# A change to a kernel

A Trainium2 kernel in Tile for eight cores. Each change is traced through the code before it is run; then its result is given, and at the end why.

## The inputs

From the reference program:

~~~python
D_MODEL = 1024
BATCH = 1
SEQ = 512
DEPTH = 1
GRID_W = 64
NA_HEADS = 8
NA_HEAD_DIM = 64
NA_WIN_H_MAX = 8
NA_WIN_W = 16
NA_WIDTH = NA_HEADS * NA_HEAD_DIM
MLA_HEADS = 8
MLA_Q_RANK = 384
MLA_KV_RANK = 256
MLA_NOPE_DIM = 64
MLA_ROPE_DIM = 32
MLA_V_DIM = 64
MLA_WIDTH = MLA_HEADS * MLA_V_DIM
ROPE_BASE = 10000.0
Q_BLOCK = 128
MIX_WIDTH = NA_WIDTH + MLA_WIDTH
IN_PROJ_WIDTH = 3 * NA_WIDTH + MLA_Q_RANK + MLA_KV_RANK + MLA_ROPE_DIM
PEER_HEADS = 8
PEER_N_KEYS = 128
PEER_N_EXPERTS = PEER_N_KEYS * PEER_N_KEYS
PEER_KEY_DIM = 256
PEER_TOPK = 16
PEER_CHUNK = 128
PLE_DIM = 256
DN_ALPHA = float((2 * DEPTH) ** 0.25)
DN_BETA = float((8 * DEPTH) ** -0.25)
LN_EPS = 1e-5
kernel_name = "hybrid_na_mla_peer_deepnorm_block"
_drawn_inputs = setup_float32
def setup_float32(seed: int = 0) -> dict:
    key = jax.random.key(0)
    ks = jax.random.split(key, 24)
    f32 = jnp.float32
    nrm = lambda k, shape, sc: jax.random.normal(k, shape, f32) * sc
    D = D_MODEL
    qd = MLA_NOPE_DIM + MLA_ROPE_DIM
    return {
        "x": nrm(ks[0], (BATCH, SEQ, D), 1.0),
        "p": nrm(ks[1], (DEPTH, BATCH, SEQ, PLE_DIM), 1.0),
        "emb_ln_g": 1.0 + nrm(ks[2], (D,), 0.02),
        "emb_ln_b": nrm(ks[3], (D,), 0.02),
        "w_in": nrm(ks[4], (DEPTH, D, IN_PROJ_WIDTH), D ** -0.5),
        "mla_q_norm_g": 1.0 + nrm(ks[5], (DEPTH, MLA_Q_RANK), 0.02),
        "mla_kv_norm_g": 1.0 + nrm(ks[6], (DEPTH, MLA_KV_RANK), 0.02),
        "w_uq": nrm(ks[7], (DEPTH, MLA_Q_RANK, MLA_HEADS * qd), MLA_Q_RANK ** -0.5),
        "w_ukv": nrm(ks[8], (DEPTH, MLA_KV_RANK, MLA_HEADS * (MLA_NOPE_DIM + MLA_V_DIM)), MLA_KV_RANK ** -0.5),
        "na_rpb": nrm(ks[9], (DEPTH, NA_HEADS, 2 * NA_WIN_H_MAX - 1, 2 * NA_WIN_W - 1), 0.5),
        "w_o": nrm(ks[10], (DEPTH, MIX_WIDTH, D), MIX_WIDTH ** -0.5 * DN_BETA),
        "ln1_g": 1.0 + nrm(ks[11], (DEPTH, D), 0.02),
        "ln1_b": nrm(ks[12], (DEPTH, D), 0.02),
        "peer_w_q": nrm(ks[13], (DEPTH, D, PEER_HEADS * PEER_KEY_DIM), D ** -0.5),
        "peer_sub_keys": nrm(ks[14], (DEPTH, 2, PEER_N_KEYS, PEER_KEY_DIM // 2), (PEER_KEY_DIM // 2) ** -0.5),
        "peer_u": nrm(ks[15], (DEPTH, PEER_N_EXPERTS, D), D ** -0.5),
        "peer_v": nrm(ks[16], (DEPTH, PEER_N_EXPERTS, D), DN_BETA * PEER_HEADS ** -0.5),
        "ple_w": nrm(ks[17], (DEPTH, PLE_DIM, D), PLE_DIM ** -0.5 * DN_BETA),
        "ple_gate_w": nrm(ks[18], (DEPTH, D, D), D ** -0.5),
        "ple_gate_b": nrm(ks[19], (DEPTH, D), 0.02),
        "ln2_g": 1.0 + nrm(ks[20], (DEPTH, D), 0.02),
        "ln2_b": nrm(ks[21], (DEPTH, D), 0.02),
    }
def setup_float32(seed=0):
    import zlib
    import numpy as np
    out = dict(_drawn_inputs(seed))
    spreads = {}
    factors = {'mla_q_norm_g': 8.0,
     'mla_kv_norm_g': 8.0,
     'ple_gate_b': 28.182,
     'ln2_g': 8.746,
     'ln2_b': 8.128,
     'na_rpb': 4.672}
    for name, (base, spread) in spreads.items():
        noise = np.random.default_rng([zlib.crc32(name.encode()), seed]).standard_normal(out[name].shape)
        drawn = base * np.exp(spread * noise) if base else spread * noise
        out[name] = __import__('jax').numpy.asarray(drawn.astype(out[name].dtype))
    for name, factor in factors.items():
        out[name] = (out[name] * factor).astype(out[name].dtype)
    return out
def setup_inputs():
    return {k: jnp.asarray(v).astype(jnp.bfloat16) for k, v in setup_float32(0).items()}
~~~

## The kernel

This version passes the check below.

~~~python
import ml_dtypes
import numpy as np
import concourse.bass as bass
import concourse.tile as tile
from concourse import mybir
from concourse.kernels.custom_comms.mesh import tile_mesh_allgather_device, tile_mesh_alltoall_device
BF = mybir.dt.bfloat16
HF = mybir.dt.float16
F32 = mybir.dt.float32
I32 = mybir.dt.int32
AF = mybir.ActivationFunctionType
ALU = mybir.AluOpType
AX = mybir.AxisListType
GROUPS = [list(range(8))]
ALL = ("core_a", "core_b", "hbm")
ALPHA = float(2 ** 0.25)
EPS = 1e-5
NEG = -1.0e30
AG = "R P F -> S P R F"
def input_shard_spec():
    return {
        "x": (None, ALL, None),
        "ple_w": (None, None, ALL),
        "ple_gate_w": (None, None, ALL),
        "ple_gate_b": (None, ALL),
        "na_rpb": (None, ALL, None, None),
        "w_uq": (None, None, ALL),
        "w_ukv": (None, None, ALL),
        "peer_w_q": (None, None, ALL),
        "peer_u": (None, ALL, None),
        "peer_v": (None, ALL, None),
    }
def _rope_tables():
    t = np.arange(512)
    row = (t // 64).astype(np.float32)
    col = (t % 64).astype(np.float32)
    inv = (10000.0 ** (-np.arange(0, 16, 2, dtype=np.float32) / 16)).astype(np.float32)
    ang = np.concatenate([row[:, None] * inv[None], col[:, None] * inv[None]], axis=-1)
    return np.cos(ang).astype(np.float32), np.sin(ang).astype(np.float32)
def _consts():
    cos, sin = _rope_tables()
    cexp = np.repeat(cos, 2, axis=1)
    sexp = np.repeat(sin, 2, axis=1)
    sexp[:, 0::2] *= -1.0
    scale = 96.0 ** -0.5
    cs = np.concatenate([np.full((64, 512), scale, np.float32), cexp.T * scale, sexp.T * scale], axis=0)
    krt = np.concatenate([cexp, sexp], axis=1)
    u = np.arange(16)
    j = np.arange(32)
    nmask = np.zeros((128, 3, 32), np.float32)
    for b, (c0, w) in enumerate(((0, 0), (16, 8), (48, 32))):
        st = np.clip(c0 + u - 8, 0, 48)
        ok = (w + j[None] >= st[:, None]) & (w + j[None] < st[:, None] + 16)
        nmask[:, b, :] = np.tile(np.where(ok, 0.0, NEG)[::-1], (8, 1))
    code = []
    for i in range(16):
        n = 16 if i == 0 else 8 if i == 1 else 5 if i < 4 else 3 if i < 8 else 1
        code += [i * 16 + j for j in range(n)]
    sel = np.zeros((8, 128, 64), np.float32)
    for c in range(8):
        sel[c, (c % 2) * 64 + np.arange(64), np.arange(64)] = 1.0
    return dict(
        sel=sel.reshape(1024, 64).astype(ml_dtypes.bfloat16),
        cs=np.ascontiguousarray(cs.astype(np.float16)),
        krt=np.ascontiguousarray(krt.astype(np.float32)),
        nmask=nmask.reshape(128, 96).copy(),
        pad=np.zeros((2, 16), np.float32).astype(ml_dtypes.bfloat16),
        code=np.broadcast_to(np.array(code, np.float32), (128, 54)).copy(),
    )
def kernel(tc, ins, outs):
    nc = tc.nc
    C = {k: nc.inline_tensor(v, name="cst_" + k) for k, v in _consts().items()}
    V, S, T, P, D = nc.vector, nc.scalar, nc.tensor, nc.gpsimd, nc.sync
    PS = bass.MemoryType.PSUM
    def allgather(out, in_, stream=None):
        tile_mesh_allgather_device(tc, out, in_, AG, replica_groups=GROUPS, stream=stream)
    def alltoall(out, in_):
        tile_mesh_alltoall_device(tc, out, in_, replica_groups=GROUPS)
    PE, DVE, ACT, SP = (mybir.EngineType.PE, mybir.EngineType.DVE, mybir.EngineType.Activation, mybir.EngineType.SP)
    with tc.manual_schedule(engines={PE, DVE, ACT, SP}):
        _body(tc, nc, ins, outs, C, V, S, T, P, D, PS, allgather, alltoall)
def _body(tc, nc, ins, outs, C, V, S, T, P, D, PS, allgather, alltoall):
    pers = tc.alloc_tile_pool(name="pers", bufs=1)
    rA = tc.alloc_tile_pool(name="rA", bufs=1)
    rB = tc.alloc_tile_pool(name="rB", bufs=1)
    rU = tc.alloc_tile_pool(name="rU", bufs=1)
    rC = tc.alloc_tile_pool(name="rC", bufs=1)
    dr = tc.alloc_tile_pool(name="dr", bufs=1, space=bass.MemoryType.DRAM)
    ps = tc.alloc_tile_pool(name="ps", bufs=2, space=PS)
    xo = pers.tile([128, 512], BF, name="xo")
    D.dma_start(out=xo[:], in_=ins["x"][0].rearrange("t (h c) -> h t c", h=2))
    wB = rC.tile([128, 8, 672], BF, name="wB")
    for g in range(2):
        D.dma_start(out=wB[:, 4 * g:4 * g + 4, :],
                    in_=ins["w_in"][0, 512 * g:512 * g + 512, 1536:2208].rearrange("(k p) c -> p k c", p=128))
    ident = pers.tile([128, 128], BF, name="ident")
    identh = pers.tile([128, 128], HF, name="identh")
    rident = rC.tile([128, 128], BF, name="rident")
    rpad = dr.tile([512], BF, name="rpad")
    prow = pers.tile([16, 128], BF, name="prow")
    prow2 = pers.tile([5, 128], BF, name="prow2")
    prow3 = pers.tile([17, 128], BF, name="prow3")
    gTp = pers.tile([128, 2, 8], BF, name="gTp")
    def load_rows(eng, dst, key, r0, n):
        src = ins[key]
        src = src[:] if len(src.shape) == 1 else src[0, :]
        eng.dma_start(out=dst[r0:r0 + n, :], in_=src.rearrange("(k p) -> k p", p=128))
    load_rows(S, prow, "emb_ln_g", 0, 8)
    load_rows(S, prow, "emb_ln_b", 8, 8)
    diag = pers.tile([128, 2, 128], BF, name="diag")
    P.iota(diag[:, 0], pattern=[[1, 128]], base=0, channel_multiplier=-1, allow_small_or_imprecise_dtypes=True)
    P.iota(diag[:, 1], pattern=[[1, 128]], base=-127, channel_multiplier=1, allow_small_or_imprecise_dtypes=True)
    S.dma_start(out=rpad[16:481].rearrange("(a c) -> a c", c=31), in_=ins["na_rpb"][0, 0, :, :])
    rp = rpad[:]
    S.dma_start(out=bass.AP(rp.tensor, rp.offset, [[481, 2], [1, 16]]), in_=C["pad"][:])
    load_rows(S, prow2, "mla_q_norm_g", 0, 3)
    load_rows(S, prow2, "mla_kv_norm_g", 3, 2)
    hot = pers.tile([128, 512], BF, name="hot")
    V.memset(hot[:], 1.0)
    mhalf = pers.tile([128, 1], F32, name="mhalf")
    V.memset(mhalf[:], -0.5)
    for o, i in ((ident, 0), (identh, 0), (rident, 1)):
        V.tensor_scalar(out=o[:], in0=diag[:, i], scalar1=0.0, scalar2=None, op0=ALU.is_equal)
    epst = pers.tile([128, 1], F32, name="epst")
    V.memset(epst[:], EPS)
    warm = pers.tile([128, 1], F32, name="warm")
    S.activation(warm[:], mhalf[:], AF.Square)
    pid = nc.sync.partition_id()
    wA = rC.tile([128, 8, 192], BF, name="wA")
    def load_wa(j):
        D.dma_start(out=wA[:, :, 64 * j:64 * j + 64],
                    in_=ins["w_in"][0].rearrange("(k p) c -> p k c", p=128)[:, :, bass.ds(pid * 64 + 512 * j, 64)])
    krt = pers.tile([128, 64], F32, name="krt")
    D.dma_start(out=krt[64:128, :], in_=C["krt"][bass.ds(pid * 64, 64), :])
    load_wa(0)
    load_wa(1)
    sel = pers.tile([128, 64], BF, name="sel")
    ones = pers.tile([1, 64], BF, name="ones")
    P.memset(ones[:], 1.0)
    kmask = pers.tile([128, 2], I32, name="kmask")
    P.memset(kmask[:, 0:1], -128)
    P.memset(kmask[:, 1:2], -256)
    kidx = pers.tile([128, 128], I32, name="kidx")
    P.iota(kidx[:], pattern=[[1, 128]], base=0, channel_multiplier=0)
    io16 = pers.tile([128, 16, 64], BF, name="io16")
    P.iota(io16[:], pattern=[[1, 16], [0, 64]], base=0, channel_multiplier=0, allow_small_or_imprecise_dtypes=True)
    io2 = pers.tile([128, 128, 2], BF, name="io2")
    P.iota(io2[:], pattern=[[1, 128], [0, 2]], base=0, channel_multiplier=0, allow_small_or_imprecise_dtypes=True)
    L, R = slice(0, 64), slice(64, 128)
    def ln_rows(src, nm, dt):
        m = len(src)
        st = pers.tile([128, 2 * m, 6], F32, name=nm + "st")
        for i in range(m):
            V.bn_stats(out=st[:, i, :], in_=src[i][:])
        V.tensor_copy(st[R, m:2 * m, :], st[L, 0:m, :])
        V.tensor_copy(st[L, m:2 * m, :], st[R, 0:m, :])
        mv = pers.tile([128, 2], F32, name=nm + "mv")
        V.bn_aggr(out=mv[:], in_=st[:])
        rs = pers.tile([128, 1], F32, name=nm + "rs")
        if m == 2:
            S.activation(rs[:], mv[:, 1:2], AF.Sqrt, bias=epst[:, 0:1])
            V.reciprocal(rs[:], rs[:])
        else:
            V.tensor_scalar(out=rs[:], in0=mv[:, 1:2], scalar1=EPS, scalar2=None, op0=ALU.add)
            P.tensor_tensor(out=rs[:], in0=rs[:], in1=mhalf[:], op=ALU.pow)
        y = pers.tile([128, 512], dt, name=nm + "y")
        if m == 2:
            nb = pers.tile([128, 1], F32, name=nm + "nb")
            V.tensor_scalar(out=nb[:], in0=mv[:, 0:1], scalar1=rs[:, 0:1], scalar2=-1.0, op0=ALU.mult, op1=ALU.mult)
        V.tensor_scalar(out=y[:, 0:512 // m], in0=src[0][:], scalar1=mv[:, 0:1], scalar2=rs[:, 0:1], op0=ALU.subtract, op1=ALU.mult)
        if m == 2:
            S.activation(y[:, 256:512], src[1][:], AF.Identity, scale=rs[:, 0:1], bias=nb[:, 0:1])
        return y
    def transpose_rows(cols, gcol, bcol, nm, dt):
        o = [pers.tile([128, 2, 2, 64], dt, name=nm + str(i)) for i in range(2)]
        pt = [ps.tile([128, 2, 2, 64], dt, name="tp") for _ in range(2)]
        for j in range(4):
            T.transpose(pt[j % 2][:, j // 2].rearrange("p h t -> p (h t)"), cols(j),
                        (ident if dt == BF else identh)[:])
        t1 = pers.tile([128, 2, 2, 64], F32, name="t1")
        for i in range(2):
            def col(c):
                return gT[:, c:c + 8].rearrange("p (h j) -> p j h", h=2)[:, 2 * i, :].unsqueeze(2).to_broadcast([128, 2, 64])
            V.tensor_tensor(out=t1[:, i], in0=pt[0][:, i], in1=col(gcol), op=ALU.mult)
            V.tensor_tensor(out=o[i][:, 0], in0=t1[:, i], in1=col(bcol), op=ALU.add)
            for h in range(2):
                k = 4 * h + 2 * i + 1
                S.activation(o[i][:, 1, h, :], pt[1][:, i, h, :], AF.Identity, scale=gT[:, gcol + k:gcol + k + 1],
                             bias=gT[:, bcol + k:bcol + k + 1])
        return o
    KS = (0, 1, 4, 5, 2, 3, 6, 7)
    def own(o, k):
        return o[(k % 4) // 2][:, k % 2, k // 4, :]
    def every(a, k, r0=0, r1=8):
        return a[(k % 4) // 2][:, r0:r1, 2 * (k % 2) + k // 4, :]
    def gather_halves(a, o):
        for i in range(2):
            allgather(a[i][:].rearrange("p r k t -> p r (k t)"), o[i][:].rearrange("p j h t -> p (j h t)"), (None, "half")[i])
    def heat(n, tag):
        wt = ps.tile([128, 512], F32, name=tag)
        for _ in range(n):
            T.matmul(wt[:], lhsT=hot[:, 0:128], rhs=hot[:], start=True, stop=True)
    heat(6, "ut")
    gT = pers.tile([128, 54], F32, name="gT")
    gps = ps.tile([128, 16], BF, name="tp")
    heat(5, "ut")
    T.transpose(gps[:], prow[:], ident[0:16, 0:16])
    y0 = ln_rows([xo], "e", HF)
    V.tensor_copy(gT[:, 0:16], gps[:])
    hTo = transpose_rows(lambda j: y0[:, 128 * j:128 * j + 128], 0, 8, "hTo", HF)
    heat(2, "ut")
    hTa = [rC.tile([128, 8, 4, 64], HF, name="hTa%d" % i) for i in range(2)]
    gather_halves(hTa, hTo)
    zq = ps.tile([64, 384], F32, name="mm")
    zk = ps.tile([128, 288], F32, name="mm")
    zk = zk[R, :]
    for k in range(8):
        T.matmul(zq[:], lhsT=own(hTo, k), rhs=wB[:, k, 0:384], start=(k == 0), stop=(k == 7))
        T.matmul(zk, lhsT=own(hTo, k), rhs=wB[:, k, 384:672], start=(k == 0), stop=(k == 7))
    wuq = rC.tile([128, 3, 128], BF, name="wuq")
    wukv = rC.tile([128, 2, 128], BF, name="wukv")
    cs = rC.tile([128, 512], HF, name="cs")
    wo = rC.tile([128, 8, 1024], BF, name="wo")
    def load_wo(hp, q):
        D.dma_start(out=wo[64 * hp:64 * hp + 64, 4 * q:4 * q + 4, :],
                    in_=ins["w_o"][0, 512 * hp + 256 * q:512 * hp + 256 * q + 256, :].rearrange("(r p) d -> p r d", p=64))
    crow = rC.tile([128, 384], HF, name="crow")
    P.memset(crow[R, 256:320], 0.0)
    QT = [rC.tile([128, 4, 8, 16], HF, name="QTn"), rC.tile([128, 512], HF, name="QTm")]
    KT = [rC.tile([128, 4, 8, 32], HF, name="KTn"), rC.tile([128, 512], HF, name="KTm")]
    Vn = rC.tile([128, 4, 2, 65], BF, name="Vn")
    Vr = rC.tile([128, 4, 65], BF, name="Vr")
    P.memset(QT[0][R], 0.0)
    P.memset(KT[0][R], 0.0)
    P.memset(Vn[:, :, :, 64:65], 1.0)
    P.memset(Vr[:, :, 64:65], 1.0)
    rn = pers.tile([128, 1], F32, name="rn")
    P.memset(rn[L, :], 1.0 / 384)
    P.memset(rn[R, :], 1.0 / 256)
    sq = rC.tile([128, 384], F32, name="sq")
    ss = pers.tile([128, 1], F32, name="ss")
    gps2 = ps.tile([128, 5], BF, name="tp")
    T.transpose(gps2[:], prow2[:], ident[0:5, 0:5])
    heat(4, "ut")
    S.activation(sq[R, 0:256], zk[:, 0:256], AF.Square, accum_out=ss[R, :])
    W = rC.tile([128, 265], BF, name="W")
    S.copy(wA[0:1, 0, 128:129], mhalf[0:1, :])
    S.activation(sq[L, :], zq[:], AF.Square, accum_out=ss[L, :])
    S.copy(gT[:, 32:37], gps2[:])
    rr = pers.tile([128, 1], F32, name="rr")
    krc = rC.tile([128, 32], F32, name="krc")
    krs = rC.tile([128, 32], F32, name="krs")
    V.tensor_scalar(out=rr[:], in0=ss[:], scalar1=rn[:, 0:1], scalar2=EPS, op0=ALU.mult, op1=ALU.add)
    load_wa(2)
    D.dma_start(out=W[:], in_=bass.AP(rp.tensor, rp.offset, [[31, 8], [1, 16], [1, 265]]))
    nmask = rC.tile([128, 3, 32], F32, name="nmask")
    D.dma_start(out=nmask[:], in_=C["nmask"][:].rearrange("p (b j) -> p b j", b=3))
    D.dma_start(out=wuq[:, :, 0:96], in_=ins["w_uq"][0].rearrange("(k p) c -> p k c", p=128))
    D.dma_start(out=wukv[:], in_=ins["w_ukv"][0].rearrange("(k p) c -> p k c", p=128))
    D.dma_start(out=cs[:], in_=C["cs"][:])
    codef = pers.tile([128, 54], F32, name="codef")
    D.dma_start(out=codef[:], in_=C["code"][:])
    load_rows(D, prow3, "ln1_g", 0, 8)
    load_rows(D, prow3, "ln1_b", 8, 8)
    load_rows(D, prow3, "ple_gate_b", 16, 1)
    for i, key in enumerate(("ln1_g", "ln1_b")):
        src = ins[key]
        src = src[:] if len(src.shape) == 1 else src[0, :]
        D.dma_start(out=gTp[:, i, :], in_=src.rearrange("(p k) -> p k", k=8))
    P.tensor_tensor(out=rr[:], in0=rr[:], in1=mhalf[:], op=ALU.pow)
    kr2 = zk[:, 256:288].rearrange("p (i two) -> p i two", two=2)
    ks2 = krs[R, :].rearrange("p (i two) -> p i two", two=2)
    sn2 = krt[R, 32:64].rearrange("p (i two) -> p i two", two=2)
    V.tensor_tensor(out=krc[R, :], in0=zk[:, 256:288], in1=krt[R, 0:32], op=ALU.mult)
    V.tensor_tensor(out=ks2[:, :, 0], in0=kr2[:, :, 1], in1=sn2[:, :, 0], op=ALU.mult)
    V.tensor_tensor(out=ks2[:, :, 1], in0=kr2[:, :, 0], in1=sn2[:, :, 1], op=ALU.mult)
    V.tensor_tensor(out=crow[R, 320:384].rearrange("p (a c) -> p a c", a=2), in0=krc[R, :].unsqueeze(1).to_broadcast([64, 2, 32]),
                    in1=krs[R, :].unsqueeze(1).to_broadcast([64, 2, 32]), op=ALU.add)
    V.tensor_scalar(out=crow[R, 0:256], in0=zk[:, 0:256], scalar1=rr[R, 0:1], scalar2=None, op0=ALU.mult)
    S.mul(crow[L, :], zq[:], rr[L, 0:1])
    qps = ps.tile([64, 512], F32, name="sc")
    kps = ps.tile([128, 512], F32, name="sc")
    def qk(ks):
        for k in ks:
            T.matmul(qps[:], lhsT=wA[:, k, 0:64], rhs=every(hTa, k), start=(k == 0), stop=(k == 7))
            T.matmul(kps[R, :], lhsT=wA[:, k, 64:128], rhs=every(hTa, k), start=(k == 0), stop=(k == 7))
    qk(KS[:4])
    ctp = [ps.tile([128, 2, 2, 64], HF, name="tp"), ps.tile([128, 2, 64], HF, name="tp")]
    for j in range(3):
        T.transpose(ctp[0][:, j].rearrange("p b t -> p (b t)") if j < 2 else ctp[1][:].rearrange("p b t -> p (b t)"),
                    crow[:, 128 * j:128 * j + 128], identh[:])
    cTo = rC.tile([128, 2, 3, 64], HF, name="cTo")
    tb = rC.tile([128, 3, 8, 32], BF, name="tb")
    wf = W[:]
    def bias(b):
        V.tensor_tensor(out=tb[:, b], in0=bass.AP(wf.tensor, wf.offset + 16 - 8 * b, [list(wf.ap[0]), [31, 8], [1, 32]]),
                        in1=nmask[:, b, :].unsqueeze(1).to_broadcast([128, 8, 32]), op=ALU.add)
    V.tensor_tensor(out=cTo[:, :, 0:2, :].rearrange("p b j t -> p j b t"), in0=ctp[0][:],
                    in1=gT[:, 32:38].rearrange("p (b j) -> p j b", b=2)[:, 0:2, :].unsqueeze(3).to_broadcast([128, 2, 2, 64]), op=ALU.mult)
    S.mul(cTo[:, 0, 2, :], ctp[1][:, 0, :], gT[:, 34:35])
    S.copy(cTo[:, 1, 2, :], ctp[1][:, 1, :])
    qk(KS[4:])
    vTn = rC.tile([128, 4, 4, 32], BF, name="vTn")
    S.mul(QT[0][L], qps[:].rearrange("p (r i u) -> p i r u", r=8, i=4), 0.125)
    kv = kps[R, :]
    def key_windows(i, eng):
        eng(KT[0][L, i:i + 2], bass.AP(kv.tensor, kv.offset + 12 * i, [list(kv.ap[0]), [8, 2], [64, 8], [1, 32]]))
    key_windows(0, V.tensor_copy)
    bias(0)
    key_windows(2, S.copy)
    bias(1)
    hTs = [rC.tile([128, 2, 2, 64], HF, name="hTs%d" % i) for i in range(2)]
    cTa = rC.tile([128, 8, 2, 3, 64], HF, name="cTa")
    allgather(cTa[:].rearrange("p r b j t -> p r (b j t)"), cTo[:].rearrange("p b j t -> p (b j t)"))
    for i in range(2):
        P.tensor_scalar(out=hTs[i][:], in0=hTo[i][:], scalar1=ALPHA, scalar2=None, op0=ALU.mult)
    V.memset(wo[0:1, 0, 0:1], 0.0)
    load_wo(0, 0)
    load_wo(0, 1)
    load_wo(1, 0)
    load_wo(1, 1)
    bc = {}
    def load_bc(key):
        bc[key] = pers.tile([64, 1024], BF, name="bc_" + key)
        src = ins[key]
        src = src[:].unsqueeze(0) if len(src.shape) == 1 else src[0:1, :]
        D.dma_start(out=bc[key][:], in_=src.to_broadcast([64, 1024]))
    def load_perm(dst, src):
        D.dma_start(out=dst[:], in_=src.rearrange("(p k) c -> p k c", k=8))
    uT = rB.tile([128, 8, 2048], BF, name="uT", offset=0)
    uview = ins["peer_u"][0].rearrange("(e p) d -> p e d", p=128)
    un = []
    def load_u(g):
        ut = rA.tile([128, 2, 1024], BF, name="un%d" % g, offset=4096 * g)
        D.dma_start(out=ut[:], in_=uview[:, 2 * g:2 * g + 2, :])
        un.append(ut)
    def load_ub(g, ut=None):
        if ut is None:
            ut = rA.tile([128, 8, 256], BF, name="un%d" % g, offset=4096 * g)
        for i in range(4):
            D.dma_start(out=ut[32 * i:32 * i + 32],
                        in_=ins["peer_u"][0, 256 * g:256 * g + 256, 256 * i:256 * i + 256].rearrange("(m r) f -> r m f", r=32))
        un.append(ut)
    skr = pers.tile([128, 2, 128], BF, name="skr")
    D.dma_start(out=skr[:], in_=ins["peer_sub_keys"][0].rearrange("a k d -> k a d"))
    for g in range(2):
        load_u(g)
    po = pers.tile([128, 4, 256], BF, name="po")
    asum = rC.tile([128, 8], F32, name="asum")
    negm = rC.tile([128, 8], F32, name="negm")
    arow = rC.tile([128, 8, 64], BF, name="arow")
    aT = rC.tile([128, 512], BF, name="aT")
    ov = {}
    ptt = {}
    dg = {}
    BIA = (0, 1, 1, 2)
    def score(n):
        i = n % 4
        sp = ps.tile([128, 256 if n < 4 else 512], F32, name="ut" if n == 2 else "sc")
        if n < 4:
            T.matmul(sp[:], lhsT=QT[0][:, i].rearrange("p r u -> p (r u)"), rhs=KT[0][:, i].rearrange("p r j -> p (r j)"), start=True, stop=False)
            T.matmul(sp[:], lhsT=rident[:], rhs=tb[:, BIA[i]].rearrange("p r j -> p (r j)"), start=False, stop=True)
        else:
            T.matmul(sp[:], lhsT=QT[1][:, 128 * i:128 * i + 128], rhs=KT[1][:], start=True, stop=True)
        V.tensor_reduce(out=negm[:, n:n + 1], in_=sp[:], axis=AX.X, op=ALU.max, negate=True)
    def diag_max(n):
        dg[n] = rC.tile([128, 128], BF, name="dg", bufs=4)
        V.tensor_scalar(out=dg[n][:], in0=ident[:], scalar1=negm[:, n:n + 1], scalar2=None, op0=ALU.mult)
    def probs(n):
        i = n % 4
        w = 2 if n < 4 else 4
        st = ps.tile([128, w, 128], F32, name=("tp", "ut")[n % 2])
        for kt in range(w):
            if n < 4:
                T.matmul(st[:, kt, :], lhsT=KT[0][:, i, 4 * kt:4 * kt + 4].rearrange("p r j -> p (r j)"), rhs=QT[0][:, i].rearrange("p r u -> p (r u)"), start=True, stop=False)
                T.matmul(st[:, kt, :], lhsT=tb[:, BIA[i], 4 * kt:4 * kt + 4].rearrange("p r j -> p (r j)"), rhs=rident[:], start=False, stop=False)
            else:
                T.matmul(st[:, kt, :], lhsT=KT[1][:, 128 * kt:128 * kt + 128], rhs=QT[1][:, 128 * i:128 * i + 128], start=True, stop=False)
            T.matmul(st[:, kt, :], lhsT=hot[:, 0:128], rhs=dg[n][:], start=False, stop=True)
        ptt[n] = rC.tile([128, 4, 128], BF, name="PT", bufs=3)
        S.activation(ptt[n][:, 0:w, :], st[:], AF.Exp)
    def vrows_na():
        vp = ps.tile([128, 4, 2, 64], BF, name="tp")
        for i in range(4):
            T.transpose(vp[:, i].rearrange("p k d -> p (k d)"), vTn[:, i].rearrange("p r c -> p (r c)"), ident[:])
        S.copy(Vn[:, :, :, 0:64], vp[:])
    def pv(n):
        hd, i = (0, n) if n < 4 else (n // 2, n % 2)
        if i == 0:
            ov[hd] = ps.tile([128, 4 if n < 4 else 2, 65], F32, name="mm")
        w = 2 if n < 4 else 4
        for kt in range(w):
            T.matmul(ov[hd][:, i, :], lhsT=ptt[n][:, kt, :], rhs=(Vn[:, i, kt, :] if n < 4 else Vr[:, kt, :]),
                     start=(kt == 0), stop=(kt == w - 1))
    def norm(n0, n1):
        o = ov[n0 // 2]
        V.reciprocal(asum[:, n0:n1], o[:, :, 64])
        V.tensor_tensor(out=arow[:, n0:n1, :], in0=o[:, :, 0:64],
                        in1=asum[:, n0:n1].unsqueeze(2).to_broadcast([128, n1 - n0, 64]), op=ALU.mult)
    def out_na():
        ap = ps.tile([64, 4, 128], BF, name="tp")
        for i in range(4):
            T.transpose(ap[:, i, :], arow[:, i, :], ident[:])
        S.copy(aT[L, :].rearrange("p (r i u) -> p i r u", r=8, i=4), ap[:].rearrange("p i (r u) -> p i r u", r=8))
    def out_mla(n0, n1, eng):
        ap = ps.tile([128, n1 - n0, 128], BF, name="tp")
        for n in range(n0, n1):
            T.transpose(ap[R, n - n0, :], arow[:, n, :], ident[:])
        eng(aT[R, 128 * (n0 - 4):128 * (n1 - 4)], ap[R].rearrange("p i q -> p (i q)"))
    qkm = []
    def mla_mm():
        qm = ps.tile([128, 512], F32, name="mm")
        for k in range(3):
            T.matmul(qm[:], lhsT=wuq[:, k, :], rhs=cTa[:, :, 0, k, :], start=(k == 0), stop=(k == 2))
        km = ps.tile([64, 512], F32, name="mm")
        for k in range(2):
            T.matmul(km[:], lhsT=wukv[:, k, 0:64], rhs=cTa[:, :, 1, k, :], start=(k == 0), stop=(k == 1))
        qkm.extend((qm, km))
    def mla_key():
        S.copy(KT[1][L, :], qkm[1][:])
    def mla_evac():
        qm, km = qkm
        V.tensor_copy(KT[1][R, :].rearrange("p (r t) -> p r t", r=8), cTa[R, :, 1, 2, :])
        V.tensor_tensor(out=QT[1][:], in0=qm[:], in1=cs[:], op=ALU.mult)
    def vrows_mla():
        vp = ps.tile([128, 4, 64], F32, name="mm")
        for kt in range(4):
            for k in range(2):
                for b in range(2):
                    T.matmul(vp[64 * b:64 * b + 64, kt, :], lhsT=cTa[:, 2 * kt + b, 1, k, :], rhs=wukv[:, k, 64:128], start=(k == 0), stop=(k == 1))
        S.copy(Vr[:, :, 0:64], vp[:])
    sw = wuq[:, :, 96:128].rearrange("p k (i two) -> p k i two", two=2)
    so = wuq[:, :, 64:96].rearrange("p k (i two) -> p k i two", two=2)
    def utrans(e, eng):
        up = ps.tile([128, 8, 128], BF, name=("sc" if e % 4 in (0, 1) else "ut"))
        for k in range(8):
            T.transpose(up[:, k, :], un[e // 2][:, e % 2, :].rearrange("p (q k) -> p k q", k=8)[:, k], ident[:])
        def evac(eng, ks=slice(0, 8)):
            if eng == 0:
                V.tensor_copy(uT[:, ks, 128 * e:128 * e + 128], up[:, ks])
            else:
                S.copy(uT[:, ks, 128 * e:128 * e + 128], up[:, ks])
        if eng is None:
            return evac
        evac(eng)
    def vtrans(e):
        src = un[e // 2][:, 4 * (e % 2):4 * (e % 2) + 4, :]
        V.transpose(out=uT[:, :, 128 * e:128 * e + 128].rearrange("p k (m r) -> p m k r", r=32),
                    in_=src.rearrange("p m (r k) -> p m k r", r=32))
    vn = ps.tile([128, 256], F32, name="mm")
    def vn_mm(ks):
        for k in ks:
            for h in range(2):
                T.matmul(vn[64 * h:64 * h + 64, :], lhsT=wA[:, k, 128:192], rhs=every(hTa, k, 4 * h, 4 * h + 4), start=(k == 0), stop=(k == 7))
    V.tensor_copy(sw[:, :, :, 0], so[:, :, :, 1])
    V.tensor_copy(sw[:, :, :, 1], so[:, :, :, 0])
    vn_mm(KS)
    score(0)
    diag_max(0)
    bias(2)
    vv = vn[:]
    for i in range(2):
        S.copy(vTn[:, 2 * i:2 * i + 2], bass.AP(vv.tensor, vv.offset + 24 * i, [list(vv.ap[0]), [8, 2], [64, 4], [1, 32]]))
    score(1)
    diag_max(1)
    score(2)
    vrows_na()
    probs(0)
    diag_max(2)
    mla_mm()
    mla_evac()
    mla_key()
    score(3)
    diag_max(3)
    probs(1)
    score(4)
    diag_max(4)
    score(5)
    vrows_mla()
    pv(0)
    diag_max(5)
    probs(2)
    pv(1)
    score(6)
    probs(4)
    diag_max(6)
    probs(3)
    pv(2)
    score(7)
    diag_max(7)
    probs(5)
    pv(3)
    norm(0, 4)
    probs(6)
    pv(4)
    probs(7)
    pv(5)
    norm(4, 6)
    out_na()
    pv(6)
    pv(7)
    mx = [None, None]
    def alt(a, n):
        return a.rearrange("p (q n c) -> p n q c", n=2, c=4)[:, n]
    def residual(c):
        mx[c] = ps.tile([128, 256], F32, name="mm")
        for j in range(4):
            for n in range(2):
                T.matmul(mx[c][64 * n:64 * n + 64, 64 * j:64 * j + 64], lhsT=own(hTs, 4 * c + j), rhs=alt(identh[:], n),
                         start=(j == 0), stop=False)
    residual(0)
    out_mla(4, 6, S.copy)
    gps3 = ps.tile([128, 17], BF, name="sc")
    T.transpose(gps3[:], prow3[:], ident[0:17, 0:17])
    S.copy(gT[:, 38:54], gps3[:, 0:16])
    S.copy(gT[:, 16:32], gTp[:].rearrange("p a k -> p (a k)"))
    S.mul(gT[:, 37:38], gps3[:, 16:17], 0.5)
    skp = ps.tile([128, 2, 128], BF, name="sc")
    for a in range(2):
        T.transpose(skp[:, a, :], skr[:, a, :], ident[:])
    skT = pers.tile([128, 2, 128], BF, name="skT")
    S.copy(skT[:], skp[:])
    norm(6, 8)
    out_mla(6, 8, V.tensor_copy)
    residual(1)
    ev0 = utrans(0, None)
    un2 = rA.tile([128, 2, 1024], BF, name="un2", offset=4096 * 2)
    V.memset(un2[0:1, 0, 0:1], 0.0)
    ev0(0)
    wq = pers.tile([128, 8, 256], BF, name="wq")
    aR = rC.tile([128, 8, 64], BF, name="aR")
    alltoall(aR[:], aT[:].rearrange("p (s t) -> p s t", s=8))
    D.dma_start(out=un2[:], in_=uview[:, 4:6, :])
    un.append(un2)
    load_u(3)
    D.dma_start(out=po[:], in_=ins["p"][0, 0, :, :].rearrange("(i p) c -> p i c", p=128))
    load_perm(wq, ins["peer_w_q"][0])
    plw = pers.tile([128, 2, 128], BF, name="plw")
    D.dma_start(out=plw[:], in_=ins["ple_w"][0].rearrange("(k p) c -> p k c", p=128))
    utrans(1, 1)
    for c in range(2):
        for r in range(8):
            for n in range(2):
                T.matmul(mx[c][64 * n:64 * n + 64, :], lhsT=aR[:, r, :], rhs=alt(wo[:, r, 512 * c:512 * c + 512], n),
                         start=False, stop=(r == 7))
    S.activation(warm[:], epst[:], AF.Sqrt)
    ev2 = utrans(2, None)
    ev2(1, slice(0, 3))
    ev3 = utrans(3, None)
    ev4 = utrans(4, None)
    ev5 = utrans(5, None)
    y1 = ln_rows(mx, "l1", BF)
    ev3(0)
    ev2(1, slice(3, 8))
    h1To = transpose_rows(lambda j: y1[:].rearrange("p (q j) -> p j q", j=4)[:, j], 16, 24, "h1To", BF)
    ev4(0)
    ev5(0)
    h1Ta = [pers.tile([128, 8, 4, 64], BF, name="h1Ta%d" % i) for i in range(2)]
    gather_halves(h1Ta, h1To)
    un4 = rA.tile([128, 8, 256], BF, name="un4", offset=4096 * 4)
    P.tensor_copy(un4[0:1, 0, 0:1], h1Ta[0][0:1, 0, 0, 0:1])
    load_ub(4, un4)
    load_ub(5)
    load_ub(6)
    load_ub(7)
    gw = rU.tile([128, 8, 128], BF, name="gw", offset=0)
    ystd = pers.tile([64, 1024], BF, name="ystd")
    for n, blk in enumerate((L, R)):
        P.tensor_copy(alt(ystd[:], n), y1[blk].rearrange("p (q c) -> p q c", c=4))
    load_perm(gw, ins["ple_gate_w"][0])
    D.dma_start(out=sel[:], in_=C["sel"][bass.ds(pid * 128, 128), :])
    codei = pers.tile([128, 54], I32, name="codei")
    V.tensor_copy(codei[:], codef[:])
    ev6 = utrans(6, None)
    ppp = ps.tile([128, 2, 512], BF, name="tp")
    for a in range(2):
        for i in range(4):
            T.transpose(ppp[:, a, 128 * i:128 * i + 128], po[:, i, 128 * a:128 * a + 128], ident[:])
    pT = pers.tile([128, 2, 512], BF, name="pT")
    S.mul(pT[:], ppp[:], 0.5)
    ev6(1)
    utrans(7, 0)
    hp1 = ps.tile([128, 8, 64], BF, name="tp")
    for c in range(8):
        T.transpose(hp1[:, c, :], ystd[:, 128 * c:128 * c + 128], ident[0:64, 0:64])
    pp = ps.tile([128, 512], F32, name="tp")
    for k in range(2):
        T.matmul(pp[:], lhsT=plw[:, k, :], rhs=pT[:, k, :], start=(k == 0), stop=(k == 1))
    ple = pers.tile([128, 512], F32, name="ple")
    S.copy(ple[:], pp[:])
    h1c = pers.tile([128, 8, 64], BF, name="h1c")
    S.copy(h1c[:], hp1[:])
    qT = pers.tile([128, 2, 512], BF, name="qT")
    Sm = pers.tile([128, 4, 2, 128], F32, name="Sm")
    qps = [ps.tile([128, 512], F32, name="mm") for _ in range(2)]
    for ks in (KS[:4], KS[4:]):
        for a in range(2):
            for k in ks:
                T.matmul(qps[a][:], lhsT=wq[:, k, 128 * a:128 * a + 128], rhs=every(h1Ta, k), start=(k == 0), stop=(k == 7))
            if ks[-1] == 7:
                S.copy(qT[:, a, :], qps[a][:])
    vtrans(8)
    vtrans(9)
    vtrans(10)
    def ustream():
        for e in range(16):
            hp = ps.tile([128, 512], F32, name=("sc", "mm")[e % 2])
            for k in KS:
                T.matmul(hp[:], lhsT=uT[:, k, 128 * e:128 * e + 128], rhs=every(h1Ta, k), start=(k == 0), stop=(k == 7))
                if k == 7:
                    S.activation(Hs[:, e, :], hp[:], AF.Gelu)
                yield
    us = ustream()
    def umm(n):
        for _ in range(n):
            next(us, None)
    umm(3)
    for b in range(2):
        if b == 1:
            vtrans(11)
        sp = ps.tile([128, 2, 2, 128], F32, name=("mm", "tp")[b])
        for i in range(2):
            for a in range(2):
                T.matmul(sp[:, i, a, :], lhsT=qT[:, a, 256 * b + 128 * i:256 * b + 128 * i + 128], rhs=skT[:, a, :], start=True, stop=True)
        V.scalar_tensor_tensor(out=Sm[:, 2 * b:2 * b + 2].rearrange("p s a k -> p (s a) k").bitcast(I32),
                               in0=sp[:].rearrange("p s a k -> p (s a) k").bitcast(I32), scalar=kmask[:, 0:1],
                               in1=kidx[:].unsqueeze(1).to_broadcast([128, 4, 128]), op0=ALU.bitwise_and, op1=ALU.bitwise_or)
    rC.release()
    rD = tc.alloc_tile_pool(name="rD", bufs=1)
    vts = []
    for g in range(8):
        vg = rA.tile([128, 2, 1024], BF, name="vt%d" % g, offset=4096 * g)
        if g == 0:
            V.memset(vg[0:1, 0, 0:1], 0.0)
        D.dma_start(out=vg[:], in_=ins["peer_v"][0].rearrange("(e p) d -> p e d", p=128)[:, 2 * g:2 * g + 2, :])
        vts.append(vg)
    bs = []
    for key in ("ln2_g", "ln2_b"):
        load_bc(key)
        bt = rD.tile([128, 256], BF, name="bs_" + key)
        for j in range(4):
            D.dma_start(out=bt[32 * j:32 * j + 32, :], in_=ins[key][0:1, 256 * j:256 * j + 256].to_broadcast([32, 256]))
        bs.append(bt)
    def vw(e, d):
        return vts[e // 2][:, e % 2, 128 * d:128 * d + 128]
    Hs = rD.tile([128, 16, 512], BF, name="Hs")
    umm(27)
    V1 = rD.tile([128, 4, 2, 16], F32, name="V1")
    for s in range(4):
        for a in range(2):
            V.max(out=V1[:, s, a, 0:8], in_=Sm[:, s, a, :])
        for a in range(2):
            V.match_replace(out=Sm[:, s, a, :], in_to_replace=V1[:, s, a, 0:8], in_values=Sm[:, s, a, :], imm_value=NEG)
        for a in range(2):
            V.max(out=V1[:, s, a, 8:16], in_=Sm[:, s, a, :])
    cand = rD.tile([128, 4, 54], F32, name="cand")
    off = 0
    for i0, ni, nj in ((0, 1, 16), (1, 1, 8), (2, 2, 5), (4, 4, 3), (8, 8, 1)):
        V.tensor_tensor(out=cand[:, :, off:off + ni * nj].rearrange("p s (i j) -> p s i j", j=nj),
                        in0=V1[:, :, 0, i0:i0 + ni].unsqueeze(3).to_broadcast([128, 4, ni, nj]),
                        in1=V1[:, :, 1, 0:nj].unsqueeze(2).to_broadcast([128, 4, ni, nj]), op=ALU.add)
        off += ni * nj
    V.scalar_tensor_tensor(out=cand[:].bitcast(I32), in0=cand[:].bitcast(I32), scalar=kmask[:, 1:2],
                           in1=codei[:].unsqueeze(1).to_broadcast([128, 4, 54]), op0=ALU.bitwise_and, op1=ALU.bitwise_or)
    CV = rD.tile([128, 4, 16], F32, name="CV")
    for s in range(4):
        V.max(out=CV[:, s, 0:8], in_=cand[:, s, :])
    for s in range(4):
        V.match_replace(out=cand[:, s, :], in_to_replace=CV[:, s, 0:8], in_values=cand[:, s, :], imm_value=NEG)
    for s in range(4):
        V.max(out=CV[:, s, 8:16], in_=cand[:, s, :])
    EG = rD.tile([128, 4, 2, 3, 16], BF, name="EG")
    ex = rD.tile([128, 4, 16], F32, name="ex")
    V.tensor_tensor(out=ex[:], in0=CV[:], in1=CV[:, :, 0:1].to_broadcast([128, 4, 16]), op=ALU.subtract)
    S.activation(ex[:], ex[:], AF.Exp)
    umm(8)
    gp = ps.tile([128, 512], F32, name="tp")
    for k in KS:
        T.matmul(gp[:], lhsT=gw[:, k, :], rhs=every(h1Ta, k), start=(k == 0), stop=(k == 7))
    th = pers.tile([128, 512], F32, name="th", tag="r1")
    r2 = pers.tile([128, 8, 64], HF, name="r2")
    S.activation(th[:], gp[:], AF.Tanh, scale=0.5, bias=gT[:, 37:38])
    gl = rD.tile([128, 512], HF, name="gl")
    P.tensor_tensor(out=th[:], in0=th[:], in1=ple[:], op=ALU.mult)
    P.tensor_tensor(out=gl[:], in0=th[:], in1=ple[:], op=ALU.add)
    ki = rD.tile([128, 128], I32, name="ki")
    V.tensor_scalar(out=ki[:], in0=V1[:].rearrange("p s a i -> p (s a i)").bitcast(I32), scalar1=127, scalar2=None, op0=ALU.bitwise_and)
    kb = rD.tile([128, 4, 2, 16], BF, name="kb")
    V.tensor_copy(kb[:].rearrange("p s a i -> p (s a i)"), ki[:])
    ab = rD.tile([128, 2, 64], I32, name="ab")
    cvi = CV[:].rearrange("p s k -> p (s k)").bitcast(I32)
    V.tensor_scalar(out=ab[:, 0, :], in0=cvi, scalar1=4, scalar2=15, op0=ALU.logical_shift_right, op1=ALU.bitwise_and)
    V.tensor_scalar(out=ab[:, 1, :], in0=cvi, scalar1=15, scalar2=None, op0=ALU.bitwise_and)
    abb = rD.tile([128, 2, 64], BF, name="abb")
    V.tensor_copy(abb[:], ab[:])
    es = rD.tile([128, 4], F32, name="es")
    for a in range(2):
        oh = rD.tile([128, 16, 64], BF, name="oh")
        V.tensor_tensor(out=oh[:], in0=abb[:, a, :].unsqueeze(1).to_broadcast([128, 16, 64]), in1=io16[:], op=ALU.is_equal)
        V.tensor_tensor(out=oh[:].rearrange("p i (s k) -> p s i k", s=4), in0=oh[:].rearrange("p i (s k) -> p s i k", s=4),
                        in1=kb[:, :, a, :].unsqueeze(3).to_broadcast([128, 4, 16, 16]), op=ALU.mult)
        for w in (8, 4, 2):
            V.tensor_tensor(out=oh[:, 0:w, :], in0=oh[:, 0:w, :], in1=oh[:, w:2 * w, :], op=ALU.add)
        V.tensor_tensor(out=EG[:, :, :, a, :], in0=oh[:, 0, :].rearrange("p (s k) -> p s k", s=4).unsqueeze(2).to_broadcast([128, 4, 2, 16]),
                        in1=oh[:, 1, :].rearrange("p (s k) -> p s k", s=4).unsqueeze(2).to_broadcast([128, 4, 2, 16]), op=ALU.add)
        if a == 0:
            V.tensor_reduce(out=es[:], in_=ex[:], axis=AX.X, op=ALU.add)
            V.reciprocal(es[:], es[:])
            for u in range(2):
                V.tensor_tensor(out=EG[:, :, u, 2, :], in0=ex[:], in1=es[:].unsqueeze(2).to_broadcast([128, 4, 16]), op=ALU.mult)
    er = rD.tile([128, 8, 48], BF, name="er")
    alltoall(er[:], EG[:].rearrange("p s u a r -> p (s u) (a r)"))
    vtrans(12)
    gr = rD.tile([128, 8, 64], HF, name="gr")
    alltoall(gr[:], gl[:].rearrange("p (r t) -> p r t", r=8))
    erc = rD.tile([128, 3, 8, 16], BF, name="erc")
    V.tensor_copy(erc[:], er[:].rearrange("p h (a r) -> p a h r", a=3))
    vtrans(13)
    umm(35)
    ep = ps.tile([128, 3, 64], F32, name="tp")
    for a in range(3):
        T.matmul(ep[:, a, :], lhsT=erc[:, a, :, :].rearrange("p h r -> p (h r)"), rhs=sel[:], start=True, stop=True)
    eT = rD.tile([128, 3, 64], BF, name="eT")
    V.tensor_copy(eT[:], ep[:])
    TA = 32
    TB2 = 64 - TA
    gsp = [rD.tile([128, 128, TA], BF, name="gsa"), rD.tile([128, 128, TB2], BF, name="gsb")]
    grp = [rU.tile([128, 8, 16, TA], BF, name="gra", offset=0), rU.tile([128, 8, 16, TB2], BF, name="grb", offset=256 * TA)]
    def gsend(h):
        alltoall(grp[h][:].rearrange("p r e t -> p r (e t)"), gsp[h][:].rearrange("p (s e) t -> p s (e t)", s=8))
    for ch in range(8):
        E1 = rD.tile([128, 4, 128, 2], BF, name="E1", bufs=3)
        E2 = rD.tile([128, 4, 128, 2], BF, name="E2", bufs=3)
        def tok(a):
            return eT[:, a, 8 * ch:8 * ch + 8].rearrange("p (c t) -> p c t", t=2).unsqueeze(2).to_broadcast([128, 4, 128, 2])
        iob = io2[:].unsqueeze(1).to_broadcast([128, 4, 128, 2])
        V.tensor_tensor(out=E2[:], in0=iob, in1=tok(1), op=ALU.is_equal)
        V.tensor_tensor(out=E1[:], in0=iob, in1=tok(0), op=ALU.is_equal)
        (P if ch in (4, 6) else V).tensor_tensor(out=E2[:], in0=E2[:], in1=tok(2), op=ALU.mult)
        if ch in (0, 1):
            vtrans(14 + ch)
        umm((12, 9, 9, 7, 7, 4, 4, 2)[ch])
        for b in range(2):
            gp = ps.tile([128, 4, 128], F32, name="ut")
            for t in range(4):
                tt = 4 * b + t
                T.matmul(gp[:, t, :], lhsT=E2[:, tt // 2, :, tt % 2], rhs=E1[:, tt // 2, :, tt % 2], start=True, stop=True)
            h, t0 = (0, 8 * ch + 4 * b) if ch < TA // 8 else (1, 8 * ch + 4 * b - TA)
            S.copy(gsp[h][:, :, t0:t0 + 4].rearrange("p e t -> p t e"), gp[:])
        if ch in (TA // 8 - 1, 7):
            gsend(ch // 7)
    umm(200)
    for h, (t0, n) in enumerate(((0, TA), (TA, TB2))):
        for e in range(16):
            hv = Hs[:, e, :].rearrange("p (r t) -> p r t", r=8)[:, :, t0:t0 + n]
            V.tensor_tensor(out=hv, in0=hv, in1=grp[h][:, :, e, :], op=ALU.mult)
        if h == 0:
            h1t = rD.tile([128, 8, 64], F32, name="h1t")
            V.tensor_tensor(out=h1t[:], in0=h1c[:], in1=gT[:, 38:46].unsqueeze(2).to_broadcast([128, 8, 64]), op=ALU.mult)
            V.tensor_tensor(out=h1t[:], in0=h1t[:], in1=gT[:, 46:54].unsqueeze(2).to_broadcast([128, 8, 64]), op=ALU.add)
            V.scalar_tensor_tensor(out=r2[:], in0=h1t[:], scalar=ALPHA, in1=gr[:], op0=ALU.mult, op1=ALU.add)
    def hs(e, t0, n):
        return Hs[:, e, :].rearrange("p (r t) -> p r t", r=8)[:, :, t0:t0 + n]
    def exch(nm, nd, n, off):
        a = rB.tile([128, 8, nd, n], BF, name="ys" + nm, offset=off)
        b = rB.tile([128, 8, nd, n], BF, name="yv" + nm, offset=off + 16 * nd * n)
        return a, b
    def send(y):
        alltoall(y[1][:].rearrange("p r d t -> p r (d t)"), y[0][:].rearrange("p r d t -> p r (d t)"))
    ya = [exch("a0", 4, TA, 0), exch("a1", 4, TA, 128 * TA)]
    yb = [exch("b0", 4, TB2, 256 * TA), exch("b1", 3, TB2, 256 * TA + 128 * TB2),
          exch("b2", 1, TB2, 256 * TA + 224 * TB2)]
    S.activation(warm[:], epst[:], AF.Sqrt)
    yp = [ps.tile([128, 8, TA], F32, name=nm) for nm in ("sc", "sc", "ut", "ut")]
    for e in range(16):
        for d in range(4):
            T.matmul(yp[d][:], lhsT=vw(e, d), rhs=hs(e, 0, TA), start=(e == 0), stop=(e == 15))
    for d in range(4):
        (V.tensor_copy if d % 2 == 0 else S.copy)(ya[0][0][:, :, d, :], yp[d][:])
    send(ya[0])
    for d in range(4):
        yq = ps.tile([128, 8, TA], F32, name=("mm", "tp")[d % 2])
        for e in range(16):
            T.matmul(yq[:], lhsT=vw(e, 4 + d), rhs=hs(e, 0, TA), start=(e == 0), stop=(e == 15))
        (V.tensor_copy if d % 2 == 0 else S.copy)(ya[1][0][:, :, d, :], yq[:])
    send(ya[1])
    def part_b(d0, between=None):
        for d in (d0, d0 + 1):
            yq = ps.tile([128, 8, TB2], F32, name="sc")
            for e in range(16):
                T.matmul(yq[:], lhsT=vw(e, d), rhs=hs(e, TA, TB2), start=(e == 0), stop=(e == 15))
            i = (0, 0, 0, 0, 1, 1, 1, 2)[d]
            S.copy(yb[i][0][:, :, d - (0, 4, 7)[i], :], yq[:])
            if d in (3, 6, 7):
                send(yb[i])
            if d == d0 and between is not None:
                between()
    def halve(y, nd, n):
        red = rD.tile([128, 7 * nd * n], HF, name="red", tag="gsa")
        def part(w, o):
            return red[:, o * nd * n:(o + w) * nd * n].rearrange("p (r d t) -> p r d t", r=w, d=nd)
        t4, t2, t1 = part(4, 0), part(2, 4), part(1, 6)
        V.tensor_tensor(out=t4, in0=y[:, 0:4], in1=y[:, 4:8], op=ALU.add)
        V.tensor_tensor(out=t2, in0=t4[:, 0:2], in1=t4[:, 2:4], op=ALU.add)
        return t2, t1
    def sums4(y, h, t0, n):
        t = rD.tile([128, 4, n], HF, name="ts%d" % n, bufs=2)
        t2, t1 = halve(y, 4, n)
        V.tensor_tensor(out=t1, in0=t2[:, 0:1], in1=t2[:, 1:2], op=ALU.add)
        V.tensor_tensor(out=t[:], in0=t1[:, 0], in1=r2[:, 4 * h:4 * h + 4, t0:t0 + n], op=ALU.add)
        return t
    def rows(t, n, tag):
        fp = ps.tile([n, 4, 128], F32, name=tag)
        for d in range(4):
            T.matmul(fp[:, d, :], lhsT=t[:, d, :], rhs=identh[:], start=True, stop=True)
        return fp
    def ln2_stat(fp, st, h):
        V.bn_stats(out=st[:, h, :], in_=fp[:].rearrange("p d c -> p (d c)"))
    def ln2(fps, st, n, nm):
        mv = pers.tile([n, 2], F32, name="mv" + nm)
        V.bn_aggr(out=mv[:], in_=st[:])
        rs = pers.tile([n, 1], F32, name="rs" + nm)
        V.tensor_scalar(out=rs[:], in0=mv[:, 1:2], scalar1=EPS, scalar2=None, op0=ALU.add)
        P.tensor_tensor(out=rs[:], in0=rs[:], in1=mhalf[0:n, :], op=ALU.pow)
        c = rB.tile([n, 1024], F32, name="c" + nm, offset=(20480 if nm == "a" else 24576))
        y = pers.tile([n, 1024], BF, name="y" + nm, tag="ly" if nm == "a" else "lz")
        for h in range(2):
            V.scalar_tensor_tensor(out=c[:, 512 * h:512 * h + 512], in0=fps[h][:].rearrange("p d c -> p (d c)"), scalar=mv[:, 0:1],
                                   in1=bc["ln2_g"][0:n, 512 * h:512 * h + 512], op0=ALU.subtract, op1=ALU.mult)
        V.scalar_tensor_tensor(out=y[:], in0=c[:], scalar=rs[:, 0:1], in1=bc["ln2_b"][0:n, :], op0=ALU.mult, op1=ALU.add)
        return y
    orow = outs[0][0].rearrange("(r t) d -> t r d", r=8)
    sta = pers.tile([TA, 2, 6], F32, name="sta")
    stb = pers.tile([128, 5, 6], F32, name="stb")
    ta0 = sums4(ya[0][1], 0, 0, TA)
    fa = [rows(ta0, TA, "tp")]
    ln2_stat(fa[0], sta, 0)
    part_b(0)
    ta1 = sums4(ya[1][1], 1, 0, TA)
    def second_rows():
        fa.append(rows(ta1, TA, "tp"))
        ln2_stat(fa[1], sta, 1)
    part_b(2, second_rows)
    oy = ln2(fa, sta, TA, "a")
    fina = rU.tile([TA, 8, 1024], BF, name="fina", offset=0)
    allgather(fina[:], oy[:])
    D.dma_start(out=orow[0:TA], in_=fina[:])
    part_b(4)
    fb = ps.tile([128, 2, 128], F32, name="ut")
    def rows_b(t2, d0, n):
        for d in range(n):
            j, c = divmod(d0 + d, 2)
            dst = fb[32 * j:32 * j + 32, c, :]
            T.matmul(dst, lhsT=r2[:, d0 + d, TA:64], rhs=identh[:], start=True, stop=False)
            for i in range(2):
                T.matmul(dst, lhsT=t2[:, i, d, :], rhs=identh[:], start=False, stop=(i == 1))
    def stat_b(j, n):
        blk = slice(32 * j, 32 * j + 32 * n)
        V.bn_stats(out=stb[blk, 0, :], in_=fb[blk].rearrange("p d c -> p (d c)"))
    def stat_copy(src, n, dst, slot):
        V.tensor_copy(stb[32 * dst:32 * dst + 32 * n, slot, :], stb[32 * src:32 * src + 32 * n, 0, :])
    t2, _ = halve(yb[0][1], 4, TB2)
    part_b(6, lambda: rows_b(t2, 0, 4))
    stat_b(0, 2)
    stat_copy(0, 2, 2, 1)
    stat_copy(0, 1, 1, 1)
    stat_copy(1, 1, 0, 1)
    stat_copy(0, 1, 3, 2)
    stat_copy(1, 1, 2, 2)
    B3 = slice(96, 128)
    t2b, _ = halve(yb[1][1], 3, TB2)
    rows_b(t2b, 4, 3)
    stat_b(2, 1)
    V.bn_stats(out=stb[B3, 0, :], in_=fb[B3, 0, :])
    for j, slot in ((0, 2), (1, 2), (3, 3)):
        stat_copy(2, 1, j, slot)
    for j in range(3):
        stat_copy(3, 1, j, 3)
    t2c, _ = halve(yb[2][1], 1, TB2)
    rows_b(t2c, 7, 1)
    V.bn_stats(out=stb[B3, 4, :], in_=fb[B3, 1, :])
    for j in range(3):
        V.tensor_copy(stb[32 * j:32 * j + 32, 4, :], stb[B3, 4, :])
    mvb = pers.tile([128, 2], F32, name="mvb")
    V.bn_aggr(out=mvb[:], in_=stb[:])
    rsb = pers.tile([128, 1], F32, name="rsb")
    S.activation(rsb[:], mvb[:, 1:2], AF.Sqrt, bias=epst[:, 0:1])
    cb = rB.tile([128, 256], F32, name="cb", offset=24576)
    oz = pers.tile([128, 256], BF, name="oz")
    V.scalar_tensor_tensor(out=cb[:], in0=fb[:].rearrange("p d c -> p (d c)"), scalar=mvb[:, 0:1], in1=bs[0][:],
                           op0=ALU.subtract, op1=ALU.mult)
    V.reciprocal(rsb[:], rsb[:])
    V.scalar_tensor_tensor(out=oz[:], in0=cb[:], scalar=rsb[:, 0:1], in1=bs[1][:], op0=ALU.mult, op1=ALU.add)
    finb = [rD.tile([64, 8, 256], BF, name="finb", tag="Hs"), rB.tile([128, 8, 256], BF, name="finc", offset=26624)]
    for i, blk in enumerate((L, R)):
        allgather(finb[i][blk], oz[blk], (None, "half")[i])
    for j in range(4):
        (D, S)[j % 2].dma_start(out=orow[TA:64, :, 256 * j:256 * j + 256], in_=finb[j // 2][32 * j:32 * j + 32])
    ps.release()
    dr.release()
    rD.release()
    rU.release()
    rB.release()
    rA.release()
    pers.release()
~~~

## The check

Each version is built for the chip and then run in the instruction-level simulator with its race detector on. The run must end, and the outputs must be finite and agree with the reference within bounds. A version can fail by a data race, a semaphore race, a deadlock, NaN or inf, wrong values, a read of memory that it has not written, or a refusal by the build. The simulator fills memory that was never written with NaN and refuses most reads of bytes that still belong to an earlier tile. Tile gives a tile its slot at its first write; tiles of one tag take their slots in the order in which the code first writes them, while other ready work may be reordered; a deadlock over slots is found when the kernel is built.

## Change 1, to the kernel above

~~~diff
--- before.py
+++ after.py
@@ -716,7 +716,7 @@
     erc = rD.tile([128, 3, 8, 16], BF, name="erc")
     V.tensor_copy(erc[:], er[:].rearrange("p h (a r) -> p a h r", a=3))
     vtrans(13)
-    umm(35)
+    umm(38)
     ep = ps.tile([128, 3, 64], F32, name="tp")
     for a in range(3):
         T.matmul(ep[:, a, :], lhsT=erc[:, a, :, :].rearrange("p h r -> p (h r)"), rhs=sel[:], start=True, stop=True)
@@ -735,11 +735,11 @@
             return eT[:, a, 8 * ch:8 * ch + 8].rearrange("p (c t) -> p c t", t=2).unsqueeze(2).to_broadcast([128, 4, 128, 2])
         iob = io2[:].unsqueeze(1).to_broadcast([128, 4, 128, 2])
         V.tensor_tensor(out=E2[:], in0=iob, in1=tok(1), op=ALU.is_equal)
-        V.tensor_tensor(out=E1[:], in0=iob, in1=tok(0), op=ALU.is_equal)
-        (P if ch in (4, 6) else V).tensor_tensor(out=E2[:], in0=E2[:], in1=tok(2), op=ALU.mult)
+        (P if ch in (2, 3) else V).tensor_tensor(out=E1[:], in0=iob, in1=tok(0), op=ALU.is_equal)
+        (P if ch == 5 else V).tensor_tensor(out=E2[:], in0=E2[:], in1=tok(2), op=ALU.mult)
         if ch in (0, 1):
             vtrans(14 + ch)
-        umm((12, 9, 9, 7, 7, 4, 4, 2)[ch])
+        umm((12, 9, 9, 4, 6, 5, 3, 2)[ch])
         for b in range(2):
             gp = ps.tile([128, 4, 128], F32, name="ut")
             for t in range(4):
~~~

### Trace

1. Hunks in order.
 - `umm(35)` becomes `umm(38)`: more steps of the generator `us` before `ep`. It touches `uT`, `h1Ta`, `Hs` and PSUM tags "sc" and "mm".
 - The `E1` compare moves to `P` for ch 2 and 3: `E1` (bufs=3), `io2`, `eT`, all SBUF.
 - The `E2` multiply is on `P` only for ch 5, where it was ch 4 and 6.
 - The tuple in the loop becomes `(12, 9, 9, 4, 6, 5, 3, 2)`: the same stream, interleaved with tag "ut".

2. Stream total. `ustream` yields once per matmul, 16 * 8 = 128. Old: 3+27+8+35 = 73, plus 54 = 127. New: 3+27+8+38 = 76, plus 50 = 126. `umm(200)` runs out the remaining 2, and `next(us, None)` ends quietly. All 16 rows of `Hs` are written before `hv = Hs[:, e, :]...` is read.

3. Do the extra three steps reach columns of `uT` not yet written? Matmul number m uses e = m // 8. At `umm(38)` the last index is 75, so e = 9, k position 3. Columns 8 to 13 were written by `vtrans(8)` through `vtrans(13)` earlier in the code. After ch 0 the count is 88 (e up to 10), then 97, 106, 110, 116, 121, 124, 126. Column block 14 starts at index 112, inside ch 4; `vtrans(14)` is written in ch 0. Block 15 starts at 120, inside ch 5; `vtrans(15)` is written in ch 1. Each producer precedes its reader.

4. Do open accumulation groups share a bank with something new? `hp` rotates "sc" for even e and "mm" for odd e, two slots each. Between `umm(38)` and `umm(200)` the other PSUM tiles are `ep` on "tp" and `gp` on "ut". A group left half done, such as e = 9 on "mm" at count 76, has its own bank; the Trainium skill on PSUM says the whole 2 KiB bank is a start's zero region, and no other start lands there. The `AF.Gelu` evacuation is emitted with position 7, before any later `S.copy`, so ACT and PE follow one program order and slots free in turn.

5. Is the moved compare legal on `P`? Operands are `io2` and `eT`, both BF in SBUF; `eT` was copied from `ep` by `V.tensor_copy`, so PSUM is not read. The Trainium skill on PSUM forbids GpSimd only the PSUM operand. The shape [128, 4, 128, 2] with broadcast steps matches the multiply that `P` also takes with `tok(2)`. Only the operator is new there, `is_equal`; the Trainium skill does not list it as excluded, and the result is 0 or 1, exact in BF.

6. Who orders `E1` for ch 2? Writer `P`, reader PE through `rhs=E1[...]`; Tile tracks this pair and places the semaphore. `io2` was written by `P.iota`, with each core serving its own 16 partitions; `eT` comes from DVE with a tracked dependence. The reads stay in the writing partition, so no Q7 core reads another core's partitions.

7. Could the slots lock up? First writes of `E1` run V, V, P, P, V, V, V, V. ch 2 takes the third slot. ch 3 needs ch 0's slot, freed by eight matmuls of ch 0 that need nothing from `P`'s later work. ch 4 on DVE needs ch 1's slot and follows ch 3's first write; meanwhile DVE has nothing ch 3's matmuls lack, since `E2` for ch 3 is compared and multiplied on DVE before it. The chain goes only backwards.

8. Does `gsend(0)`, after ch 3, hold `P` ahead of `E1` for ch 3? Its input `gsp[0]` is finished by the `S.copy` of ch 3, which depends on the matmuls reading that `E1`; the dependence puts the compare first. The ch 5 multiply then follows `E2` from DVE, whose slot came from ch 2. It reads and rewrites `E2` in place before ch 5's matmuls, and no earlier exchange needs it. ch 4 and 6 multiplies return to DVE directly after their compares, with Tile's tracking.

9. Space: no new tile or size appears. Arithmetic values are the same; only engine and interleave differ.

10. Weighing: the riskiest new access is the `P` compare writing the reused `E1` slot in ch 3 while PE may still read ch 0; the slot release, dependent on all ch 0 readers, closes it. The remaining doubt is the operator on that engine. The forecast is a pass.

Verdict before the run: it passes the check (chance of passing: 89 in 100).

### Result

The version was refused by the build.

~~~text
AssertionError: tensor_tensor on nc.gpsimd: is_equal with in0 dt.bfloat16, in1 dt.bfloat16 and out dt.bfloat16 has no Pool-engine datapath: with a floating-point out the Pool engine runs only pow, or add, subtract and mult on floating-point inputs (neuron-cc: NCC_IBIR766 "the Pool engine only supports pow/add/subtract/mult for float TensorTensor", or NCC_IXCG966 / NCC_IXCG083 when in0 is a 32- or 64-bit integer); use nc.vector.tensor_tensor
~~~

## Trying a fix

The message says that a `tensor_tensor` on `nc.gpsimd` with `is_equal`, two bfloat16 inputs and a bfloat16 `out` has no Pool datapath: with a floating-point output, Pool runs only `pow`, or `add`, `subtract` and `mult` on floating-point inputs. The only such compare is the changed `E1` line, where `P if ch in (2, 3)` picks Pool; `iob`, `tok(0)` and `E1` are all `BF`. The build meets it first at ch 2, and ch 3 would repeat it. The other `is_equal` lines use `V`. The compare must return to `V`. To keep Pool sharing the work of ch 2 and ch 3, their `E2` multiply can move instead: `mult` is in the permitted list, and ch 5 already takes it on `P`. The new `umm` counts stay.

~~~diff
--- before.py
+++ after.py
@@ -736,6 +736,6 @@
         iob = io2[:].unsqueeze(1).to_broadcast([128, 4, 128, 2])
         V.tensor_tensor(out=E2[:], in0=iob, in1=tok(1), op=ALU.is_equal)
-        (P if ch in (2, 3) else V).tensor_tensor(out=E1[:], in0=iob, in1=tok(0), op=ALU.is_equal)
-        (P if ch == 5 else V).tensor_tensor(out=E2[:], in0=E2[:], in1=tok(2), op=ALU.mult)
+        V.tensor_tensor(out=E1[:], in0=iob, in1=tok(0), op=ALU.is_equal)
+        (P if ch in (2, 3, 5) else V).tensor_tensor(out=E2[:], in0=E2[:], in1=tok(2), op=ALU.mult)
         if ch in (0, 1):
             vtrans(14 + ch)
~~~

Pool now gets only `mult` on BF operands, the form that the passing kernel ran for ch 4 and ch 6. The new point is that the multiplies of ch 2 and ch 3 come before `gsend(0)`, which depends on their matmuls, so the order is forward. `E2` keeps three slots, and no tile is added. The stream reaches 126 before `umm(200)`, with blocks 14 and 15 written before counts 112 and 120. A pass is likely. Chance of passing: 93 in 100.

The patched version passed the check.

The run confirms that the kernel builds and passes with the `E1` compare back on `V` and the `E2` multiplies of ch 2, 3 and 5 on `P`; the patched version was not run on a chip. The patch cures the fault and adds no order for its own sake. It gives up the compare on `P`, and the two chunks keep a share of Pool work by another operation. The new `umm` counts were not tested alone.

## Why change 1 failed

The deciding rule comes from the message: whether the Pool engine accepts a tensor_tensor operator depends on its input and output dtypes, and with a bfloat16 output `is_equal` is not accepted. The unrolled Python loop applies it chunk by chunk while the kernel is built, so the build stops with the assertion and nothing is simulated.

Before the change both compares of the loop stood on `V`, and its `P` line carried `ALU.mult`. The other `P.tensor_tensor` lines use `ALU.pow`, `ALU.mult` and `ALU.add`, all inside the rule.

The trace in hindsight. Step 5 stood at the deciding place and closed it wrongly. It noted "Only the operator is new there, `is_equal`" and then let it through without a rule or an example that allows it on that engine.

The printed code gave a warning: every `P.tensor_tensor` in the passing kernel uses `pow`, `mult` or `add`, and every tensor_tensor `is_equal` stands on `V`. That shows no precedent, though not the rule itself; the datapath list is in the message. Step 10 named the operator as a remaining doubt yet ranked the slot reuse as riskier.

The counts of step 2 hold on recount: 76 plus 50 is 126, with 2 left for `umm(200)`. The indices of step 3 also hold, and the patched version keeps both.

To carry over. When a tensor_tensor moves to the Pool engine, check the ALU operator together with the input and output dtypes: with a floating-point out only pow builds, or add, subtract and mult on floating-point inputs, so an `is_equal` with a bfloat16 out is refused.
